# A change to a kernel

A Trainium2 kernel in raw Bass. Each change is traced through the code before it is run; then its result is given, and at the end why.

## The inputs

From the reference program:

~~~python
D_MODEL = 1024
BATCH = 1
SEQ = 2048
DEPTH = 2
EPS = 1e-6
GLA_HEADS = 4
GLA_DK = 64
GLA_DV = 128
GLA_GATE_RANK = 16
GLA_TAU = 16.0
GLA_CHUNK = 64
GLA_WIDTH = GLA_HEADS * GLA_DV
MLA_HEADS = 4
MLA_Q_RANK = 256
MLA_KV_RANK = 128
MLA_NOPE = 128
MLA_ROPE = 64
MLA_V = 128
MLA_QBLOCK = 128
MLA_WIDTH = MLA_HEADS * MLA_V
ROPE_THETA = 10000.0
SG_GROUPS = 8
SG_WIDTH = 2 * D_MODEL
SG_CHUNK = 128
N_EVEN = (DEPTH + 1) // 2
N_ODD = DEPTH // 2
EVEN_SPLITS = (GLA_HEADS * GLA_DK, GLA_HEADS * GLA_DK, GLA_WIDTH, GLA_GATE_RANK, GLA_GATE_RANK, GLA_WIDTH,
               MLA_Q_RANK, MLA_KV_RANK, MLA_ROPE, MLA_WIDTH)
EVEN_IN = sum(EVEN_SPLITS)
ODD_IN = 3 * SG_WIDTH
kernel_name = "hybrid_gla_mla_gmlp_encoder"
_drawn_inputs = setup_inputs
def setup_inputs(seed: int = 0) -> dict:
    key = jax.random.key(seed)
    ks = jax.random.split(key, 32)
    nrm = lambda k, shape, s: jax.random.normal(k, shape, jnp.float32) * s
    gain = lambda k, shape: 1.0 + nrm(k, shape, 0.02)
    D = D_MODEL
    x = nrm(ks[0], (BATCH, SEQ, D), 1.0)
    c = nrm(ks[1], (BATCH, D), 1.0)
    positions = jnp.arange(SEQ, dtype=jnp.int32)[None, :] + jax.random.randint(ks[2], (BATCH, 1), 0, 1024, jnp.int32)
    return {
        "x": x,
        "c": c,
        "positions": positions,
        "w_mod": nrm(ks[3], (DEPTH, D, 3 * D), 0.5 * D ** -0.5),
        "b_mod": nrm(ks[4], (DEPTH, 3 * D), 0.1),
        "g_pre": gain(ks[5], (DEPTH, D)),
        "g_post": gain(ks[6], (DEPTH, D)),
        "w_in_e": nrm(ks[7], (N_EVEN, D, EVEN_IN), D ** -0.5),
        "gla_w_gate_f": nrm(ks[8], (N_EVEN, GLA_GATE_RANK, GLA_HEADS * GLA_DK), GLA_GATE_RANK ** -0.5),
        "gla_b_gate_f": nrm(ks[9], (N_EVEN, GLA_HEADS * GLA_DK), 0.5),
        "gla_w_gate_b": nrm(ks[10], (N_EVEN, GLA_GATE_RANK, GLA_HEADS * GLA_DK), GLA_GATE_RANK ** -0.5),
        "gla_b_gate_b": nrm(ks[11], (N_EVEN, GLA_HEADS * GLA_DK), 0.5),
        "gla_g_norm": gain(ks[12], (N_EVEN, GLA_DV)),
        "mla_g_q": gain(ks[13], (N_EVEN, MLA_Q_RANK)),
        "mla_w_uq": nrm(ks[14], (N_EVEN, MLA_Q_RANK, MLA_HEADS * (MLA_NOPE + MLA_ROPE)), MLA_Q_RANK ** -0.5),
        "mla_g_kv": gain(ks[15], (N_EVEN, MLA_KV_RANK)),
        "mla_w_ukv": nrm(ks[16], (N_EVEN, MLA_KV_RANK, MLA_HEADS * (MLA_NOPE + MLA_V)), MLA_KV_RANK ** -0.5),
        "w_out_e": nrm(ks[17], (N_EVEN, GLA_WIDTH + MLA_WIDTH, D), (GLA_WIDTH + MLA_WIDTH) ** -0.5),
        "w_in_o": nrm(ks[18], (N_ODD, D, ODD_IN), D ** -0.5),
        "sg_g_norm": gain(ks[19], (N_ODD, SG_WIDTH)),
        "sg_b_norm": nrm(ks[20], (N_ODD, SG_WIDTH), 0.02),
        "sg_w_s": nrm(ks[21], (N_ODD, SG_GROUPS, SG_CHUNK, SG_CHUNK), SG_CHUNK ** -0.5),
        "sg_b_s": 1.0 + nrm(ks[22], (N_ODD, SG_GROUPS, SG_CHUNK), 0.1),
        "w_out_o": nrm(ks[23], (N_ODD, SG_WIDTH, D), SG_WIDTH ** -0.5),
    }
def setup_inputs(seed=0):
    import zlib
    import numpy as np
    out = dict(_drawn_inputs(seed))
    spreads = {}
    factors = {'g_pre': 3.381,
     'g_post': 6.079,
     'gla_g_norm': 8.0,
     'mla_g_q': 8.0,
     'mla_g_kv': 8.0,
     'sg_g_norm': 8.0,
     'sg_b_norm': 8.0,
     'sg_b_s': 2.708}
    for name, (base, spread) in spreads.items():
        noise = np.random.default_rng([zlib.crc32(name.encode()), seed]).standard_normal(out[name].shape)
        drawn = base * np.exp(spread * noise) if base else spread * noise
        out[name] = __import__('jax').numpy.asarray(drawn.astype(out[name].dtype))
    for name, factor in factors.items():
        out[name] = (out[name] * factor).astype(out[name].dtype)
    return out
~~~

## The kernel

This version passes the check below. Parts that the changes do not touch are left out, as marked.

~~~python
from contextlib import ExitStack
import numpy as np
import concourse.bass as bass
from concourse import mybir
F32 = mybir.dt.float32
F32R = mybir.dt.float32r
I32 = mybir.dt.int32
ALU = mybir.AluOpType
ACT = mybir.ActivationFunctionType
AX = mybir.AxisListType.X
ds = bass.ds
P = 128
D = 1024
S = 2048
KD = D // P
NT = S // P
NB = S // 512
EPS = 1e-6
TAU = 16.0
GH, DK, DV, RANK = 4, 64, 128, 16
MH, NOPE, ROPE, MV = 4, 128, 64, 128
QR, KVR = 256, 128
# ... lines 23 to 27 left out
SM_SCALE = float(NOPE + ROPE) ** -0.5
# ... lines 29 to 42 left out
def emit(nc, a, out):
# ... lines 44 to 51 left out
    gla_vs = scratch("gla_vs", (NT, P, GH * DV + 2 * DV))
# ... lines 53 to 56 left out
    with ExitStack() as ctx:
# ... lines 58 to 91 left out
        PS = ctx.enter_context(nc.psum_tensor("PS", [P, 8, 512], F32))
# ... lines 93 to 99 left out
        def const_pool(pool):
# ... lines 101 to 103 left out
            pool.memset(eps, EPS).then_inc(s_set, 1)
# ... lines 105 to 190 left out
        def norm_act(act, m):
# ... lines 192 to 202 left out
            else:
                act.wait_ge(s_h32[1], m // 2 + 1)
                act.activation(hTh[:, k, b], nt(l)[:, m % 4, :], ACT.Copy).then_inc(s_hh, 1)
        def norm_pool_front(pool, g):
            for p in range(2):
# ... lines 208 to 210 left out
                pool.tensor_scalar(small[:, r], small[:, c], 1.0 / D, EPS, ALU.mult, ALU.add).then_inc(s_rs, 1)
# ... lines 212 to 236 left out
        def norm_pe(pe, m):
# ... lines 238 to 242 left out
            elif m == 36:
# ... lines 244 to 266 left out
        def tile_block(pe, s, tb, bank, w, normed=None):
            b = slice(tb * 512, (tb + 1) * 512)
            for k in range(KD):
                if normed is not None:
                    pe.wait_ge(s_hl, normed + k + 1)
                pe.matmul(PS[:, bank, :], w[1][:, s, k, :], hTh[:, k, b], start=(k == 0), stop=False)
                pe.matmul(PS[:, bank, :], w[1][:, s, k, :], hTl[:, k, b], start=False, stop=False)
                mm = pe.matmul(PS[:, bank, :], w[2][:, s, k, :], hTh[:, k, b], start=False, stop=(k == KD - 1))
# ... lines 275 to 291 left out
        def proj_evict(act, j):
# ... lines 293 to 296 left out
            act.activation(pev[:, j % 2, :], PS[:, j % 2, :], ACT.Silu if g >= T_GZ else ACT.Copy).then_inc(s_pev, 1)
# ... lines 298 to 304 left out
        def first_split_act(act, g):
            act.wait_ge(s_wr[g], 16)
            act.activation(whi0[:, g, :, :].rearrange("p k c -> p (k c)"), wraw0[:, g, :], ACT.Copy).then_inc(s_whi, 1)
# ... lines 308 to 443 left out
        def gates_dve(dve, i):
            bank = 2 + 2 * (i % 2)
# ... lines 446 to 448 left out
            for u in range(2):
                dve.wait_ge(s_ga, 6 * i + u + 1)
                dve.tensor_scalar(gt2[:, u, :], PS[:, bank + u, :], gb2[:, n:n + 1], 0.0, ALU.add, ALU.min).then_inc(s_gmin, 1)
# ... lines 452 to 547 left out
        def level_pe(pe, y):
# ... lines 549 to 554 left out
            for l in range(NLV + 1):
                o = (l - 1) % (NLV + 1) * HB
                for b in range(2):
                    mine = slice(HB * b, HB * b + HB)
                    its = slice(HB * (1 - b), HB * (2 - b)) if l == 0 else mine
                    for h in range(2):
                        r = slice(DK * h, DK * h + DK)
# ... lines 562 to 584 left out
        def level_across(act, y):
# ... lines 586 to 589 left out
            for b in range(2):
                mine = slice(HB * b, HB * b + HB)
                op = act.activation(l_att[mine, p, :, HB * (1 - b):HB * (2 - b)], PS[mine, 2 + 2 * p:4 + 2 * p, NLV * HB:4 * P],
                                    ACT.Copy)
# ... lines 594 to 598 left out
        vv = at("vv", X0 + 65 * K, [P, GH * DV])
        st = at("st", X0 + 67 * K, [P, 2, 2, DV])
# ... lines 601 to 607 left out
        s_bs = sem("s_bs")
# ... lines 609 to 625 left out
        def back_store_v(sp, n):
            sp.wait_ge(s_bv, n + 1)
            sp.dma_start(gla_vs[NT - 1 - n, :, 0:GH * DV], vv[:, :]).then_inc(s_bvs, 16)
        def back_store_s(sp, n):
            sp.wait_ge(s_bs, 2 + 2 * n)
            sp.dma_start(gla_vs[NT - 1 - n, :, GH * DV:], st[:, n % 2, :, :].rearrange("p h v -> p (h v)")).then_inc(s_bss[n % 2], 16)
# ... lines 632 to 634 left out
        def back_values(act, n):
# ... lines 636 to 639 left out
            act.activation(vv[:, :], PS[:, 7, :], ACT.Copy).then_inc(s_bv, 1)
        def back_start(dve):
            dve.wait_ge(s_gst, 32 * NG)
            dve.wait_ge(s_gtot, 2 * NG + 1)
            dve.memset(st[:, :, :, :], 0.0).then_inc(s_bs, 2)
# ... lines 645 to 653 left out
        def back_state(dve, n):
            dve.wait_ge(s_bc, n + 1)
            dve.wait_ge(s_bs, 2 + 2 * n)
            if n:
                dve.wait_ge(s_bss[(n + 1) % 2], 16 * ((n + 1) // 2))
            for p in range(2):
                dve.scalar_tensor_tensor(st[:, 1 - n % 2, p, :], st[:, n % 2, p, :], gtot[:, 2 + p, NT - 1 - n:NT - n],
                                         PS[:, 6, (2 + p) * DV:(3 + p) * DV], ALU.mult, ALU.add).then_inc(s_bs, 1)
        def back_turn(pe, n):
            pe.wait_ge(s_bk, n + 1)
            if n:
                pe.wait_ge(s_bkT, n)
                pe.wait_ge(s_bv, n)
                pe.wait_ge(s_bs, 2 + 2 * n)
# ... lines 668 to 672 left out
        def back_contribution(pe, n):
            pe.wait_ge(s_bkT, n + 1)
            pe.wait_ge(s_bv, n + 1)
            if n:
                pe.wait_ge(s_bs, 2 + 2 * n)
            for h in range(GH):
                r = slice(DK * (h % 2), DK * (h % 2) + DK)
                mm = pe.matmul(PS[r, 6, (2 + h // 2) * DV:(3 + h // 2) * DV], kfT[:, h * DK:(h + 1) * DK],
                               vv[:, h * DV:(h + 1) * DV], start=True, stop=True)
# ... lines 682 to 827 left out
        m_vs = [at("m_vs%d" % s, M0 + (32 + 8 * s) * K, [P, GH * DV + 2 * DV]) for s in range(4)]
# ... lines 829 to 832 left out
        m_st = at("m_st", M0 + 30 * K, [P, 2, 2, DV])
        m_kT = [at("m_kT%d" % p, M0 + (55 + 8 * p) * K, [P, 2 * P]) for p in range(2)]
# ... lines 835 to 841 left out
        ck32 = at("ck32", M0 + 87 * K, [P, S])
# ... lines 843 to 852 left out
        wqn = at("wqn", M0 + 83 * K, [P, MH, QR])
        wkn = at("wkn", M0 + 190 * K, [P, MH, KVR])
        nst = at("nst", M0 + 159 * K, [P, 2, 512])
        rst = at("rst", M0 + 163 * K, [P, 2, 512])
        rsw = at("rsw", M0 + 167 * K, [P, 2, 512])
        cosb = at("cosb", M0 + 171 * K, [P, 2, 512])
        sinb = at("sinb", M0 + 175 * K, [P, 2, 512])
# ... lines 860 to 870 left out
        mcol = at("mcol", X0 + 69 * K + 576, [P, 8])
        rq2 = at("rq2", M0 + 196 * K + 32, [P, 2, NT])
# ... lines 873 to 880 left out
        s_pkv, E_pkv = s_gmin, 4 * NG
        s_pwh = sem("s_pwh")
        s_pwl, E_pwl = s_ga, 6 * NG
        s_psq = sem("s_psq")
        s_pss = sem("s_pss")
        s_pr = sem("s_pr")
        s_prb = sem("s_prb")
        s_pn = sem("s_pn")
        s_ph = sem("s_ph")
        s_pk = sem("s_pk")
        s_plo = sem("s_plo")
        s_qp = sem("s_qp")
        s_qa = sem("s_qa")
        s_qd = sem("s_qd")
        s_qn = [sem("s_qn0"), sem("s_qn1")]
        s_qr = [sem("s_qr0"), sem("s_qr1")]
        s_ml = [sem("s_ml%d" % s) for s in range(4)]
        s_msx = sem("s_msx")
        s_mqf = sem("s_mqf")
        s_mkf = sem("s_mkf")
        s_mkt = sem("s_mkt")
        s_mkT = sem("s_mkT")
        s_mc = sem("s_mc")
        s_ms = sem("s_ms")
        s_mo = sem("s_mo")
        s_mos = sem("s_mos")
        s_mss = sem("s_mss")
        s_mrr = sem("s_mrr")
        s_mrb = sem("s_mrb")
        s_mor = sem("s_mor")
        s_mgz = sem("s_mgz")
        s_mst = [sem("s_mst0"), sem("s_mst1")]
        s_mzl, E_mzl = s_ll, 16 * NT
        s_mla, E_mla = s_lk, 16 * NT // 2
        s_wqr, E_wqr = s_bl[0], 32 * NT
        s_fold, E_fold = s_bl[1], 16 * NT
        def blk(tb):
            return slice(tb * 512, (tb + 1) * 512)
        Q_COL = {1: 0, 3: 1, 4: 4, 5: 6, 6: 2, 7: 5, 8: 7, 9: 3}
        Q_ORD = {n: o for o, n in enumerate(Q_COL)}
        NOPE_USE, ROT_USE, SWAP_USE = (1, 3, 6, 9), (4, 7), (5, 8)
        LAT_USES = {1: ((0,), (1,)), 2: ((2, 3), (4,)), 3: ((5,), (6, 7)), 4: ((8,), (9,))}
        N_ANG = 11
# ... lines 924 to 931 stand in the diff
            sp.dma_start(cq32[:, :, blk(tb)], projT[T_CQ:T_CQ + 2, :, blk(tb)].rearrange("n p c -> p n c")).then_inc(s_pl[tb % 2], 16)
            sp.dma_start(ck32[:, blk(tb)], projT[T_CKV, :, blk(tb)]).then_inc(s_pl[tb % 2], 16)
        def pos_load(sp, tb):
            if tb:
                sp.wait_ge(s_ang, N_ANG * (tb - 1) + 1)
            sp.dma_start((posi if tb else pos0)[:, :], a["pos"][:, blk(tb)].broadcast_to([P, 512])).then_inc(s_pos, 16)
        def lat_consts(sp):
            sp.dma_start(mcol[:, 0:3], a["cst"][:, C_INVF:C_N]).then_inc(s_rot, 16)
            sp.dma_start(mcol[:, 3:5], a["gq"]).then_inc(s_rot, 16)
            sp.dma_start(mcol[:, 5:6], a["gkv"]).then_inc(s_rot, 16)
        def lat_weights(sp):
            sp.dma_start(wqn[:, :, :], a["wqn"]).then_inc(s_pw, 16)
            sp.dma_start(wkn[:, :, :], a["wkn"]).then_inc(s_pw, 16)
            sp.dma_start(wq[:, :, :], a["wq"]).then_inc(s_wqr, 16)
        def rope_keys(sp, tb):
            if tb:
                sp.wait_ge(s_krl, E_krl + 80 * tb)
            for dst, to, src, n in ((kr32, 0, 0, 64), (kr32, 64, 0, 64), (krs, 0, 32, 32), (krs, 32, 0, 64), (krs, 96, 0, 32)):
                sp.dma_start(dst[to:to + n, blk(tb)], projT[T_GA, O_RKR + src:O_RKR + src + n, blk(tb)]).then_inc(s_krl, 16)
        def nope_store(act, tb, n):
            m = 4 * tb + n
            act.wait_ge(s_qa, m + 1)
            act.dma_start(q_all[:, n * S + tb * 512:n * S + (tb + 1) * 512], nst[:, n % 2, :]).then_inc(s_qn[n % 2], 16)
        def rope_store(sp, tb, r):
            sp.wait_ge(s_qd, 6 * tb + 3 * r + 3)
            for h in range(2):
                c = (2 * r + h) * S + tb * 512
                sp.dma_start(q_rot[:, c:c + 512], rst[h * ROPE:(h + 1) * ROPE, r, :]).then_inc(s_qr[r], 16)
        def lat_sp(sp, t):
            if t in POS_AT:
                pos_load(sp, POS_AT[t])
            if t % 4 == 1 and 0 < t // 4 < NB:
                rope_keys(sp, t // 4)
            if t in (2, 6):
                lat_load(sp, 2 + t // 4)
            for r in range(2):
                if t >= 4 + r and (t - r) % 4 == 0:
                    rope_store(sp, (t - r) // 4 - 1, r)
        def fold_pe(pe):
            pe.wait_ge(s_pw, 32)
            pe.wait_ge(s_mm, NU)
            pe.wait_ge(s_mb, NU)
            for k in range(2):
                for h in range(MH):
                    mm = pe.matmul(PS[:, 3 + 2 * k, h * KVR:(h + 1) * KVR], wqn[:, h, k * P:(k + 1) * P], wkn[:, h, :],
                                   start=True, stop=True)
                mm.then_inc(s_fold, 1)
        def lat_weights_act(act):
            act.wait_ge(s_rot, 48)
            act.wait_ge(s_wqr, E_wqr + 16)
            for k in range(2):
                act.activation(wqh[:, k, 512:], wq[:, k, :], ACT.Identity, bias=zero[:, 0:1], scale=mcol[:, 3 + k:4 + k]).then_inc(s_pwh, 1)
            main_turned(act, 1)
            for k in range(2):
                act.wait_ge(s_fold, E_fold + k + 1)
                act.activation(wqh[:, k, 0:512], PS[:, 3 + 2 * k, :], ACT.Identity, bias=zero[:, 0:1], scale=mcol[:, 3 + k:4 + k]
                               ).then_inc(s_pwh, 1)
        def lat_weights_dve(dve):
            dve.wait_ge(s_rot, 48)
            for k in range(2):
                dve.wait_ge(s_pwh, k + 1)
                dve.scalar_tensor_tensor(wql[:, k, 512:], wq[:, k, :], mcol[:, 3 + k:4 + k], wqh[:, k, 512:].bitcast(F32),
                                         ALU.mult, ALU.subtract).then_inc(s_pwl, 1)
            for k in range(2):
                dve.wait_ge(s_pwh, k + 3)
                dve.scalar_tensor_tensor(wql[:, k, 0:512], PS[:, 3 + 2 * k, :], mcol[:, 3 + k:4 + k], wqh[:, k, 0:512].bitcast(F32),
                                         ALU.mult, ALU.subtract).then_inc(s_pwl, 1)
        def lat_act(act, t):
            tb, ph = t // 4, t % 4
            if ph == 0 and 1 <= tb:
                act.wait_ge(s_krd, E_krd + 4 * (tb - 1) + 3)
                act.activation(krh[:, blk(tb - 1)], kr32[:, blk(tb - 1)], ACT.Copy).then_inc(s_ph, 1)
            if t == 0:
                lat_weights_act(act)
            if ph == 0 and tb < NB:
                act.wait_ge(s_pl[tb % 2], 32 * (tb // 2 + 1))
                if tb:
                    act.wait_ge(s_pss, tb)
                act.activation(sqq[:, :, :], cq32[:, :, blk(tb)], ACT.Square).then_inc(s_psq, 1)
                act.activation(sqk[:, :], ck32[:, blk(tb)], ACT.Square).then_inc(s_psq, 1)
                act.activation(cqh[:, :, blk(tb)], cq32[:, :, blk(tb)], ACT.Copy).then_inc(s_ph, 1)
            if tb < NB and ph == (1 if tb else 2):
                act.wait_ge(s_ang, N_ANG * (tb + 1))
                if tb >= 2:
                    act.wait_ge(s_qd, 6 * (tb - 1))
                    act.wait_ge(s_krd, E_krd + 4 * (tb - 1))
                ang = cosb[:, tb % 2, :] if tb else ang0[:, :]
                act.activation(sinb[:, tb % 2, :], ang, ACT.Sin, scale=mcol[:, 1:2]).then_inc(s_sin, 1)
                act.activation(absb[:, :], ang, ACT.Abs).then_inc(s_sin, 1)
                act.wait_ge(s_sin, E_sin + 3 * tb + 2)
                act.activation(cosb[:, tb % 2, :], absb[:, :], ACT.Sin, bias=mcol[:, 2:3], scale=-1.0).then_inc(s_sin, 1)
            if ph == 3 and tb < NB:
                act.wait_ge(s_pn, tb + 1)
                act.activation(ckh[:, blk(tb)], ck32[:, blk(tb)], ACT.Copy).then_inc(s_ph, 1)
            if t == 5:
                act.wait_ge(s_pkv, E_pkv + 16)
                act.activation(wvh[:, :], wv[:, :], ACT.Copy).then_inc(s_pwh, 1)
        def lat_evict(act, t):
            if 2 <= t:
                m = t - 2
                tb, n = m // 4, NOPE_USE[m % 4]
# ... lines 1033 to 1039 stand in the diff
                lat_weights_dve(dve)
            if ph == 0 and 1 <= tb:
                b = blk(tb - 1)
                dve.wait_ge(s_ph, 3 * tb)
                dve.tensor_tensor(krl[:, b], kr32[:, b], krh[:, b].bitcast(F32), ALU.subtract).then_inc(s_krd, 1)
            if ph == 0 and tb < NB:
                b = blk(tb)
                dve.wait_ge(s_ph, 3 * tb + 1)
                dve.wait_ge(s_psq, 2 * tb + 2)
                dve.tensor_tensor(cql[:, :, b], cq32[:, :, b], cqh[:, :, b].bitcast(F32), ALU.subtract).then_inc(s_plo, 1)
# ... lines 1050 to 1061 stand in the diff
                dve.wait_ge(s_krl, E_krl + 80 * (tb + 1))
                dve.wait_ge(s_sin, E_sin + 3 * tb + 3)
                dve.tensor_tensor(kr32[:, b], kr32[:, b], cosb[:, tb % 2, :], ALU.mult).then_inc(s_krd, 1)
                dve.tensor_tensor(krs[:, b], krs[:, b], sinb[:, tb % 2, :], ALU.mult).then_inc(s_krd, 1)
                dve.wait_ge(s_krd, E_krd + 4 * tb + 2)
                dve.tensor_tensor(kr32[:, b], kr32[:, b], krs[:, b], ALU.add).then_inc(s_krd, 1)
                dve.wait_ge(s_ph, 3 * tb + 2)
                dve.tensor_tensor(ckl[:, b], ck32[:, b], ckh[:, b].bitcast(F32), ALU.subtract).then_inc(s_plo, 1)
            if t == 6:
                dve.wait_ge(s_pwh, 5)
                dve.tensor_tensor(wvl[:, :], wv[:, :], wvh[:, :].bitcast(F32), ALU.subtract).then_inc(s_pwl, 1)
            if 1 <= t <= NT:
                tb, ph = lat_phase(t)
                r = ph - 3
                if r >= 0:
                    n = SWAP_USE[r]
                    dve.wait_ge(s_qp, 8 * tb + Q_ORD[n] + 1)
                    if r:
# ... lines 1080 to 1086 stand in the diff
                    r, n = r + 1, ROT_USE[r + 1]
                    dve.wait_ge(s_qp, 8 * tb + Q_ORD[n] + 1)
# ... lines 1089 to 1095 stand in the diff
            c2 = float(np.float32(np.round((2 * np.pi - c1) * 2 ** 20) / 2 ** 20))
            c3 = float(np.float32(2 * np.pi - c1 - c2))
            lim = float(np.nextafter(np.float32(np.pi), np.float32(0)))
            ang = cosb[:, tb % 2, :] if tb else ang0[:, :]
            turn, mturned = (turns, mturn) if tb >= 2 else (turns0, mturn0)
            if k == 0:
                pool.wait_ge(s_pos, E_pos + 16 * (tb + 1))
                if tb >= 2:
                    pool.wait_ge(s_qd, 6 * (tb - 1))
                    pool.wait_ge(s_krd, E_krd + 4 * (tb - 2) + 2)
                pool.tensor_copy(ang, (posi if tb else pos0)[:, :]).then_inc(s_ang, 1)
                return
            pool.wait_ge(s_ang, N_ANG * tb + k)
            if k == 1:
                pool.wait_ge(s_rot, 48)
                pool.tensor_tensor(ang, ang, mcol[:, 0:1].broadcast_to([P, 512]), ALU.mult).then_inc(s_ang, 1)
            elif k == 2:
                pool.tensor_scalar(turn[:, :], ang, float(1 / (2 * np.pi)), magic, ALU.mult, ALU.add).then_inc(s_ang, 1)
            elif k == 3:
                pool.tensor_scalar(turn[:, :], turn[:, :], -magic, None, ALU.add).then_inc(s_ang, 1)
            elif k == N_ANG - 1:
                pool.tensor_scalar(ang, ang, lim, -lim, ALU.min, ALU.max).then_inc(s_ang, 1)
            elif k % 2 == 0:
                pool.tensor_scalar(mturned[:, :], turn[:, :], -(c1, c2, c3)[k // 2 - 2], None, ALU.mult).then_inc(s_ang, 1)
            else:
                pool.tensor_tensor(ang, ang, mturned[:, :], ALU.add).then_inc(s_ang, 1)
        def lat_pool(pool, t):
            if t >= 2:
                tb, part = (t + 2) // 4, (t + 2) % 4
                if tb < NB and part < 3:
                    for k in range(4 * part, min(4 * part + 4, N_ANG)):
                        lat_angle(pool, tb, k)
            if t % 4 == 1 and t // 4 < NB:
                tb = t // 4
                r = rq2[:, :, 4 * tb:4 * tb + 4]
                pool.wait_ge(s_pr, 2 * tb + 2)
                pool.tensor_tensor(r, r, negh[:, 0:8].rearrange("p (a b) -> p a b", a=2), ALU.pow).then_inc(s_pk, 1)
        def lat_pe(pe, t, part):
            if not 1 <= t <= NT:
# ... lines 1135 to 1151 stand in the diff
                        tok = slice(u * P, (u + 1) * P)
                        for k in range(2):
                            pe.matmul(bank[:, u:u + 1], sqq[:, k, tok], ones[:, 0:1], start=(k == 0), stop=(k == 1))
                        mm = pe.matmul(bank[:, 4 + u:5 + u], sqk[:, tok], ones[:, 0:1], start=True, stop=True)
                    mm.then_inc(s_pss, 1)
                elif n == 2:
                    pe.wait_ge(s_pk, tb + 1)
                    for u in range(4):
                        mm = pe.matmul(bank[:, u * P:(u + 1) * P], rq2[:, 1, 4 * tb + u:4 * tb + u + 1].broadcast_to([P, P]),
                                       ident[:, :], start=True, stop=True)
                    mm.then_inc(s_prb, 1)
                else:
                    if n == 1:
                        if tb == 0:
                            pe.wait_ge(s_pwl, E_pwl + 4)
                        pe.wait_ge(s_plo, 2 * tb + 1)
                    c = slice(Q_COL[n] * P, (Q_COL[n] + 1) * P)
                    for k in range(2):
                        pe.matmul(bank, wqh[:, k, c], cqh[:, k, blk(tb)], start=(k == 0), stop=False)
                        pe.matmul(bank, wqh[:, k, c], cql[:, k, blk(tb)], start=False, stop=False)
                        mm = pe.matmul(bank, wql[:, k, c], cqh[:, k, blk(tb)], start=False, stop=(k == 1))
                    mm.then_inc(s_qp, 1)
# ... lines 1174 to 1180 stand in the diff
            for u in range(2):
                sp.wait_ge(s_las[u], 16 * (t + 1))
            sp.dma_start(attT[t % 4][:, :, :], gla_a[t, :, :, :]).then_inc(s_mla[t % 4], 16)
        def main_vs(sp, t):
            sp.wait_ge(s_bvs, 16 * (NT - t))
            sp.wait_ge(s_bss[(NT - 1 - t) % 2], 16 * ((NT - 1 - t) // 2 + 1))
            sp.dma_start(m_vs[t % 4][:, :], gla_vs[t, :, :]).then_inc(s_mla[t % 4], 16)
        def main_factors(act, t):
            s, p = t % 4, t % 2
            act.wait_ge(s_ml[s], 16 * (t // 4 + 1))
            if t >= 2:
                act.wait_ge(s_mqf, 2 * (t - 1))
                act.wait_ge(s_mkf, t - 1)
            act.activation(m_x[p][:, 0, :, :], m_fe[s][:, 0], ACT.Exp, scale=1.0 / TAU).then_inc(s_msx, 1)
            for h in range(2):
                act.activation(m_x[p][:, 1, h, :], m_fe[s][:, 1, h, :], ACT.Exp, bias=gtots[:, 2 + h, t:t + 1],
                               scale=-1.0 / TAU).then_inc(s_msx, 1)
                act.activation(m_x[p][:, 2, h, :], m_fe[s][:, 0, h, :], ACT.Exp, bias=gtots[:, h, t:t + 1],
                               scale=-1.0 / TAU).then_inc(s_msx, 1)
        def main_sp(sp):
            def load(t):
                if t >= 4:
                    sp.wait_ge(s_mo, t - 3)
                    sp.wait_ge(s_mc, t - 3)
                main_fk(sp, t)
                main_vs(sp, t)
                main_att(sp, t)
            def load_z(t):
                if t >= 4:
                    sp.wait_ge(s_mgz, t - 3)
                sp.dma_start(m_z[t % 4][:, :, :], chnk[t, :, C_Z:C_Z + 4, :]).then_inc(s_mzl[t % 4], 16)
            def store(t):
                sp.wait_ge(s_mgz, t + 1)
                sp.dma_start(mixT[0:GH, :, t * P:(t + 1) * P].rearrange("h p c -> p h c"), og[:, t % 2, :, :]
                             ).then_inc(s_mst[t % 2], 16)
            lat_load(sp, 0)
            level_store(sp, NU - 2)
            for j in (NBLK - 2, NBLK - 1):
                stored(sp, j)
            load_z(0)
            load(2)
            level_store(sp, NU - 1)
            pos_load(sp, 1)
# ... lines 1224 to 1253 left out
        def main_turned(act, t):
# ... lines 1255 to 1257 left out
            act.activation(m_kT[t % 2][:, :], PS[:, 6, 0:2 * P], ACT.Copy).then_inc(s_mkT, 1)
# ... lines 1259 to 1263 left out
                act.activation(osq[:, :], PS[:, o_bank(t), :], ACT.Square).then_inc(s_mos, 1)
            def normed(t):
                act.wait_ge(s_mrr, 2 * t + 2)
                if t:
                    act.wait_ge(s_mrb, t)
                for h in range(GH):
                    op = act.activation(onr[:, h * P:(h + 1) * P], PS[:, o_bank(t), h * P:(h + 1) * P], ACT.Identity,
                                        bias=zero[:, 0:1], scale=ocol[:, t % 2, h:h + 1])
                op.then_inc(s_mor, 1)
            for t in range(NT + 2):
                if 1 < t < NT:
                    main_turned(act, t)
                if t == 0:
                    for y in range(NU - 2, NU):
                        level_across(act, y)
                lat_evict(act, t)
                if 1 <= t <= NT:
                    squares(t - 1)
                if t >= 2:
                    nope_store(act, (t - 2) // 4, (t - 2) % 4)
                if t and t + 1 < NT:
                    main_factors(act, t + 1)
                if 1 <= t <= NT:
                    normed(t - 1)
                lat_act(act, t)
        def main_dve(dve):
            dve.wait_ge(s_pb, 8 + NBLK)
            dve.memset(m_st[:, 0, :, :], 0.0).then_inc(s_gm, 1)
            dve.tensor_scalar(ggn[:, :], ggn[:, :], float(DK) ** -0.5, None, ALU.mult).then_inc(s_gm, 1)
            dve.wait_ge(s_gm, 8)
            def q_states(t):
                s = t % 4
                dve.wait_ge(s_msx, t * 5 + 5)
                if t >= 2:
                    dve.wait_ge(s_mo, t - 1)
                for e in range(2):
                    r = slice(DK * e, DK * e + DK)
                    dve.tensor_tensor(qf[t % 2][r, :, e:GH:2, :],
                                      m_kq[s][r, :, 1].unsqueeze(1).broadcast_to([DK, 2, 2, P]),
                                      m_x[t % 2][r, 0:2], ALU.mult).then_inc(s_mqf, 1)
            def state(t):
                dve.wait_ge(s_mc, t + 1)
                if t:
                    dve.wait_ge(s_mo, t)
# ... lines 1308 to 1314 stand in the diff
                    dve.wait_ge(s_mor, t - 1)
                dve.tensor_reduce(ocol[:, t % 2, :], osq[:, :].rearrange("p (h c) -> p h c", h=GH), AX, ALU.add).then_inc(s_mss, 1)
                dve.wait_ge(s_mss, t + 1)
                dve.tensor_scalar(ocol[:, t % 2, :], ocol[:, t % 2, :], 1.0 / (DK * DV), EPS, ALU.mult, ALU.add
                                  ).then_inc(s_mrr, 1)
            def gated(t):
                dve.wait_ge(s_mrb, t + 1)
                dve.wait_ge(s_mzl[t % 4], E_mzl + 16 * (t // 4 + 1))
                if t >= 2:
                    dve.wait_ge(s_mst[t % 2], 16 * (t // 2))
                dve.scalar_tensor_tensor(og[:, t % 2, :, :].rearrange("p h c -> p (h c)"), PS[:, n_bank(t), :], ggn[:, 0:1],
                                         m_z[t % 4][:, :, :].rearrange("p h c -> p (h c)"), ALU.mult, ALU.mult).then_inc(s_mgz, 1)
            q_states(0)
            for y in range(NU - 2, NU):
                level_sums(dve, y)
            for t in range(NT + 2):
                if 1 <= t <= NT:
                    mean(t - 1)
                if t >= 2:
                    gated(t - 2)
                if t + 1 < NT:
                    q_states(t + 1)
                if t < NT - 1:
                    state(t)
                lat_dve(dve, t)
        def main_pool(pool):
            def k_state(t):
                pool.wait_ge(s_msx, t * 5 + 5)
                if t >= 2:
                    pool.wait_ge(s_mkt, t - 1)
                pool.tensor_tensor(m_kf[:, t % 2, :, :], m_kq[t % 4][:, :, 0], m_x[t % 2][:, 2, :, :], ALU.mult).then_inc(s_mkf, 1)
            def rstd(t):
                pool.wait_ge(s_mrr, 2 * t + 1)
                pool.tensor_tensor(ocol[:, t % 2, :], ocol[:, t % 2, :], negh[:, 0:GH], ALU.pow).then_inc(s_mrr, 1)
            k_state(0)
            for t in range(NT + 2):
                if 1 <= t <= NT:
                    rstd(t - 1)
                if t + 1 < NT:
                    k_state(t + 1)
                lat_pool(pool, t)
                if t == NT - 1:
                    for u in range(2):
                        query_split(pool, u, 0, u, False)
        def main_pe(pe):
            pe.wait_ge(s_bkT, NT)
            pe.wait_ge(s_bv, NT)
            pe.sem_inc(s_mla[0], 16)
            def turn(t):
                pe.wait_ge(s_mkf, t + 1)
                if t:
                    pe.wait_ge(s_mkT, t)
                for p in range(2):
                    mm = pe.transpose(PS[:, 6, p * P:(p + 1) * P], m_kf[:, t % 2, p, :], ident[:, :])
                mm.then_inc(s_mkt, 1)
            def contribution(t):
                pe.wait_ge(s_mkT, t + 1)
# ... lines 1372 to 1381 stand in the diff
                s = t % 4
                pe.wait_ge(s_mqf, 2 * t + 2)
                if t:
                    pe.wait_ge(s_ms, 2 * t)
                if t < 2:
                    pe.wait_ge(s_gm, 8)
                    pe.wait_ge(s_pev, NBLK - 1 + t)
                    pe.wait_ge(s_bs, 2 * NT)
                if t >= 2:
                    pe.wait_ge(s_mor, t - 1)
                vals = m_vs[s] if t else vv
                for h in range(GH):
                    o = PS[:, o_bank(t), h * P:(h + 1) * P]
                    back = m_vs[s][:, (GH + h // 2) * DV:(GH + 1 + h // 2) * DV] if t else st[:, (NT - 1) % 2, h // 2, :]
                    pe.matmul(o, attT[s][:, h, :], vals[:, h * DV:(h + 1) * DV], start=True, stop=False)
                    pe.matmul(o, qf[t % 2][:, 0, h, :], m_st[:, t % 2, h // 2, :], start=False, stop=False)
                    mm = pe.matmul(o, qf[t % 2][:, 1, h, :], back, start=False, stop=True)
# ... lines 1399 to 1407 stand in the diff
                    mm = pe.transpose(PS[:, n_bank(t), h * P:(h + 1) * P], onr[:, h * P:(h + 1) * P], ident[:, :])
                mm.then_inc(s_mrb, 1)
            turn(0)
            level_pe(pe, NU - 1)
            for t in range(NT + 1):
                if t < NT:
                    contribution(t)
                lat_pe(pe, t, 0)
                if t < NT:
                    outputs(t)
                if t == 0:
                    turn(1)
                    fold_pe(pe)
                if t + 1 < NT and t:
                    turn(t + 1)
                lat_pe(pe, t, 1)
                if t:
                    turned_out(t - 1)
        mvh = at("mvh", M0, [P, MH, S], F32R)
        mvl = at("mvl", M0 + 32 * K, [P, MH, S], F32R)
        pb_ = at("pb_", M0 + 111 * K, [P, 2, S])
        pt = at("pt", M0 + 127 * K, [P, NT, 2, 2 * P], F32R)
        dgh = at("dgh", M0 + 64 * K, [P, 2, P], F32R)
        dgl = at("dgl", M0 + 65 * K, [P, 2, P], F32R)
        qraw = at("qraw", M0 + 68 * K, [P, 2, 2, P])
        qsl = at("qsl", M0 + 76 * K, [P, 2, 3, P], F32R)
        diag = at("diag", M0 + 168 * K, [P, 2, P])
        mzt = at("mzt", M0 + 169 * K, [P, 2 * P])
        ost = at("ost", M0 + 170 * K, [P, 2 * P])
        mx4 = at("mx4", M0 + 171 * K, [P, 2, 4])
        rs4 = at("rs4", M0 + 171 * K + 32, [P, 2, 4])
        mx1 = at("mx1", M0 + 171 * K + 64, [P, 2])
        nm = at("nm", M0 + 171 * K + 96, [P, 2])
        rsm = at("rsm", M0 + 171 * K + 128, [P, 2])
        rinv = at("rinv", M0 + 171 * K + 160, [P, 2])
        macc1 = at("macc1", M0 + 172 * K, [P, 3 * D])
        mw1 = at("mw1", M0 + 184 * K, [P, 2, 512])
        maccg = at("maccg", M0 + 159 * K, [P, D])
        s_kp = sem("s_kp")
        s_kh = sem("s_kh")
        s_kl = sem("s_kl")
        def piece_pe(pe, n):
            if n >= 2:
                pe.wait_ge(s_kl, n - 1)
            bank, tok = PS[:, 6 + n % 2, :], slice(n * P, (n + 1) * P)
            pe.matmul(bank, ckh[:, tok], wvh[:, :], start=True, stop=False)
            pe.matmul(bank, ckl[:, tok], wvh[:, :], start=False, stop=False)
            pe.matmul(bank, ckh[:, tok], wvl[:, :], start=False, stop=True).then_inc(s_kp, 1)
        def piece_act(act, n):
            act.wait_ge(s_kp, n + 1)
            act.activation(mvh[:, :, n * P:(n + 1) * P], PS[:, 6 + n % 2, :].rearrange("p (h c) -> p h c", h=MH), ACT.Copy
# ... lines 1459 to 1511 left out
        def mod1_pe(pe):
# ... lines 1513 to 1515 left out
            for bank, src in ((1, macc1[:, 2 * D:2 * D + 512]), (2, macc1[:, 2 * D + 512:]), (3, maccg[:, 0:512])):
                mm = pe.matmul(PS[:, bank, :], ones[:, :], src, start=True, stop=True)
# ... lines 1518 to 1520 left out
        def mod1_end(dve):
            mod_end(dve, 1)
            for bank, m, j in ((1, 1, 0), (2, 1, 1), (3, 0, 0), (4, 0, 1)):
                g = gate[:, m, j * 512:(j + 1) * 512]
                if bank == 4:
                    dve.wait_ge(s_mps, 3)
                dve.tensor_tensor(g, PS[:, bank, :], g, ALU.mult).then_inc(s_mod, 1)
        def attn_pe(pe):
            def scores(h, N, u, banks):
                pe.wait_ge(s_q, N * 3 + 9)
                for b in banks:
                    pe.wait_ge(s_exp, N * 4 + b + 1)
                    o, c = PS[:, b, :], blk(b)
# ... lines 1534 to 1563 left out
            def step(h, i):
# ... lines 1565 to 1568 left out
                for u in range(2):
# ... lines 1570 to 1580 left out
                    if opening and u == 0:
# ... lines 1582 to 1587 left out
                        pe.wait_ge(s_mgz, NT)
# ... lines 1589 to 1615 left out
            pe.wait_ge(s_qa, 4 * NB)
            pe.wait_ge(s_qd, 6 * NB)
# ... lines 1618 to 1631 left out
        def attn_act(act):
            def exps(N, i, u, b):
# ... lines 1634 to 1636 left out
                act.activation(pb_[:, u, blk(b)], PS[:, b, :], ACT.Exp, bias=nm[:, u:u + 1],
                               scale=rq2[:, 0, ds(i * 2 + u, 1)], accum_out=rs4[:, u, b:b + 1]).then_inc(s_exp, 1)
            def his(N, J, u, c):
                act.wait_ge(s_T, N * 4 + c + 9)
                act.wait_ge(s_O, J * 4 + (c + 1 if u == 0 else 4))
                act.activation(pt[:, 4 * c:4 * c + 4, 0, u * P:(u + 1) * P], PS[:, 4 + c % 2, :].rearrange("p (k q) -> p k q", k=4),
                               ACT.Copy).then_inc(s_hi, 1)
# ... lines 1644 to 1679 left out
            act.wait_ge(s_qa, 4 * NB)
# ... lines 1681 to 1685 left out
        def attn_dve(dve):
            def maximum(N, i, u, b):
                dve.wait_ge(s_S, N * 4 + b + 9)
                dve.tensor_reduce(mx4[:, u, b:b + 1], PS[:, b, :], AX, ALU.max).then_inc(s_nm, 1)
                if b == 3:
# ... lines 1691 to 1693 left out
                    dve.tensor_scalar(nm[:, u:u + 1], mx1[:, u:u + 1], rq2[:, 0, ds(i * 2 + u, 1)], -1.0, ALU.mult, ALU.mult
# ... lines 1695 to 1766 left out
        def query_split(pool, N, I, u, used=True):
# ... lines 1768 to 1797 left out
        def attn_sp(sp):
# ... lines 1799 to 1812 left out
            def step(h, i, last):
# ... lines 1814 to 1820 left out
                elif h:
# ... lines 1822 to 1931 left out
        def out_act_w(act, l, k):
            o, c = O_W[l], o_c(l, k)
            act.wait_ge(s_owr[c % 2], 32 * (c // 2 + 1))
            act.activation(o["h"][:, k, :], o["wr"][:, c % 2, :], ACT.Copy).then_inc(s_owh, 1)
        def out_act_g(act, l, k):
# ... lines 1937 to 1940 left out
            act.activation(o["gh"][:, c % 2, :], o["gr"][:, c % 2, :], ACT.Copy).then_inc(s_ofh, 1)
# ... lines 1942 to 1946 left out
        def out_act(act, l, between=None, after=None):
# ... lines 1948 to 1956 left out
            def split(t, i, u):
# ... lines 1958 to 1963 left out
                act.activation(o["fh"][:, u, :, :], o["f"][:, u % OF[l], :, :], ACT.Copy).then_inc(s_ofh, 1)
            def squares(t, i, u, bank=None):
# ... lines 1966 to 1968 left out
                b = 4 * u if bank is None else bank
# ... lines 1970 to 2020 left out
        def out_dve(dve, l, between=None, after=None):
# ... lines 2022 to 2024 left out
            def tile(t, i, u, bank=None):
                n, b = NT * l + t, 4 * u if bank is None else bank
# ... lines 2027 to 2140 left out
        def v_act_split(act, n):
            act.wait_ge(s_vr, n * 16 + 16)
            for k in range(KD):
                act.wait_ge(s_vk, n * KD + k + 1)
                act.activation(vsh[:, k, :], vsr[:, k, :], ACT.Copy).then_inc(s_vhi, 1)
# ... lines 2146 to 2217 left out
        def v_pool(pool):
            pool.wait_ge(s_vs, NT)
            pool.tensor_scalar(vrs[:, :], vmv[:, :, 1], EPS, None, ALU.add).then_inc(s_vs, 1)
            pool.wait_ge(s_vs, NT + 1)
            pool.tensor_tensor(vrs[:, :], vrs[:, :], negh[:, 0:NT], ALU.pow).then_inc(s_vs, 1)
        def v_pe(pe):
            def tile(n, p):
# ... lines 2225 to 2227 left out
                for k in range(KD):
# ... lines 2229 to 2238 left out
                    elif k == KD - 1:
# ... lines 2240 to 2287 left out
        s_wcl, E_wcl = s_ms, 2 * NT - 2
# ... lines 2289 to 2295 left out
        s_zme, E_zme = s_mgz, NT
# ... lines 2297 to 2305 left out
        def cnt(j, per, add=0):
# ... lines 2307 to 2373 left out
        def part_hi(act, m):
# ... lines 2375 to 2381 left out
            act.activation(h_tile(hTh, idx, kk), tile[:, :], ACT.Copy).then_inc(s_hch, 1)
# ... lines 2383 to 2394 left out
        def pair_load(sp, j, ahead, wait=True, ns=range(4)):
# ... lines 2396 to 2417 left out
        def pair_hi(act, j, ahead, k):
# ... lines 2419 to 2429 left out
            act.activation(w_part(k, 0), W_SRC[k], ACT.Copy).then_inc(s_wch, 1)
# ... lines 2431 to 2513 left out
        def uz_act(act):
            for k in range(2, 7):
                pair_hi(act, (0, 0, 0), 0, k)
            def unit(j):
# ... lines 2518 to 2534 left out
                act.activation(zu2[:, :], PS[:, 2 + u, :], ACT.Copy).then_inc(s_zp, 1)
# ... lines 2536 to 2634 left out
        def uz_pe(pe):
            def product(j, k):
                h, i, u = j
                bank = (2 + u, 4, 5, 6, 5, 6, 2 + u)[k]
# ... lines 2639 to 2644 left out
                elif k == 1:
                    pe.wait_ge(s_zu, E_zu + cnt(j, 2, -1))
                elif k == 2:
                    pe.wait_ge(s_zc21, E_zc21 + cnt(j, 1))
                elif k == 3:
                    pe.wait_ge(s_zc12, E_zc12 + cnt(j, 1))
                elif k == 4:
                    pe.wait_ge(s_zu, E_zu + cnt(j, 2, 2))
                elif k == 5:
# ... lines 2654 to 2656 left out
                o = PS[:, bank, :]
# ... lines 2658 to 2695 left out
        def last_evicted(pe, t):
            if t == 0:
                pe.wait_ge(s_zme, E_zme + 2 * NU_)
            elif t == 1:
                pe.wait_ge(s_zg, E_zg + 2 * NU_)
            elif t == 2:
# ... lines 2702 to 2781 left out
def lay_out(x, c, positions, w_mod, b_mod, g_pre, g_post, w_in_e, gla_w_gate_f, gla_b_gate_f,
# ... lines 2783 to 2804 left out
    wuq, wukv = mla_w_uq[0].reshape(QR, MH, NOPE + ROPE), mla_w_ukv[0].reshape(KVR, MH, NOPE + MV)
# ... lines 2806 to 2838 left out
~~~

## The check

Each version is built for the chip and then run in the instruction-level simulator with its race detector on. The run must end, and the outputs must be finite and agree with the reference within bounds. A version can fail by a data race, a semaphore race, a deadlock, NaN or inf, wrong values, a read of memory that it has not written, or a refusal by the build. The simulator fills memory that was never written with NaN and refuses most reads of bytes that still belong to an earlier tile. The race detector takes semaphore waits and drains, with what follows from them, as order. Queue order serves between TensorE's matmuls and transposes, except in the row-tile case below; on another engine it does not order a compute instruction's write after an earlier compute instruction's read, whatever the distance. It also counts as data races, when nothing orders them, two engines on one PSUM bank and 32-partition quadrant, reads included; two matmuls from different row tiles of one tiling mode into one bank and quadrant; and two Pool instructions in which different Q7 cores both read or both write the same 16 partitions, the cores being counted from each operand's start partition. A wait on an engine's compute instruction covers its earlier compute instructions. Most reads of SBUF or PSUM bytes last written under another tensor's name are refused, padding included.

## Change 1, to the kernel above

~~~diff
--- before.py
+++ after.py
@@ -924,8 +924,18 @@
         POS_AT = {3: 2, 7: 3}
         def lat_phase(t):
             return (t - 1) // 4, (t - 1) % 4 + 1
-        def l_bank(n):
-            return 4 + n % 2
+        def l_bank(tb, n):
+            return (4, 5, 7, 3)[(10 * tb + n) % 4]
+        def lat_read(pe, g):
+            tb, n = divmod(g, 10)
+            if n == 0:
+                pe.wait_ge(s_pr, 2 * tb + 2)
+            elif n == 2:
+                pe.wait_ge(s_pn, tb + 1)
+            elif n in NOPE_USE:
+                pe.wait_ge(s_qa, 4 * tb + NOPE_USE.index(n) + 1)
+            else:
+                pe.wait_ge(s_qd, 6 * tb + {4: 1, 5: 2, 7: 4, 8: 5}[n])
         def lat_load(sp, tb):
             if tb >= 2:
                 sp.wait_ge(s_pl[tb % 2], 32)
@@ -1033,7 +1043,7 @@
                 act.wait_ge(s_qp, 8 * tb + Q_ORD[n] + 1)
                 if m >= 2:
                     act.wait_ge(s_qn[m % 2], 16 * (m // 2))
-                act.activation(nst[:, m % 2, :], PS[:, l_bank(n), :], ACT.Copy).then_inc(s_qa, 1)
+                act.activation(nst[:, m % 2, :], PS[:, l_bank(tb, n), :], ACT.Copy).then_inc(s_qa, 1)
         def lat_dve(dve, t):
             tb, ph = t // 4, t % 4
             if t == 0:
@@ -1050,12 +1060,12 @@
             if ph == 1 and tb < NB:
                 r = slice(4 * tb, 4 * tb + 4)
                 dve.wait_ge(s_pss, tb + 1)
-                dve.tensor_scalar(rq2[:, 0, r], PS[:, l_bank(0), 0:4], 1.0 / QR / SM_SCALE ** 2, EPS / SM_SCALE ** 2, ALU.mult,
+                dve.tensor_scalar(rq2[:, 0, r], PS[:, l_bank(tb, 0), 0:4], 1.0 / QR / SM_SCALE ** 2, EPS / SM_SCALE ** 2, ALU.mult,
                                   ALU.add).then_inc(s_pr, 1)
-                dve.tensor_scalar(rq2[:, 1, r], PS[:, l_bank(0), 4:8], 1.0 / KVR, EPS, ALU.mult, ALU.add).then_inc(s_pr, 1)
+                dve.tensor_scalar(rq2[:, 1, r], PS[:, l_bank(tb, 0), 4:8], 1.0 / KVR, EPS, ALU.mult, ALU.add).then_inc(s_pr, 1)
             if ph == 2 and tb < NB:
                 dve.wait_ge(s_prb, tb + 1)
-                dve.scalar_tensor_tensor(ck32[:, blk(tb)], ck32[:, blk(tb)], mcol[:, 5:6], PS[:, l_bank(2), :], ALU.mult, ALU.mult
+                dve.scalar_tensor_tensor(ck32[:, blk(tb)], ck32[:, blk(tb)], mcol[:, 5:6], PS[:, l_bank(tb, 2), :], ALU.mult, ALU.mult
                                          ).then_inc(s_pn, 1)
             if ph == 3 and tb < NB:
                 b = blk(tb)
@@ -1080,7 +1090,7 @@
                         dve.wait_ge(s_qd, 6 * tb + 3)
                     elif tb:
                         dve.wait_ge(s_qd, 6 * tb)
-                    dve.tensor_tensor(rsw[:, r, :], PS[:, l_bank(n), :], sinb[:, tb % 2, :], ALU.mult).then_inc(s_qd, 1)
+                    dve.tensor_tensor(rsw[:, r, :], PS[:, l_bank(tb, n), :], sinb[:, tb % 2, :], ALU.mult).then_inc(s_qd, 1)
                     dve.wait_ge(s_qd, 6 * tb + 3 * r + 2)
                     dve.tensor_tensor(rst[:, r, :], rst[:, r, :], rsw[:, r, :], ALU.add).then_inc(s_qd, 1)
                 if 0 <= r + 1 < 2:
@@ -1089,7 +1099,7 @@
                     if tb:
                         dve.wait_ge(s_qr[r], 32 * tb)
                     dve.wait_ge(s_sin, E_sin + 3 * tb + 3)
-                    dve.tensor_tensor(rst[:, r, :], PS[:, l_bank(n), :], cosb[:, tb % 2, :], ALU.mult).then_inc(s_qd, 1)
+                    dve.tensor_tensor(rst[:, r, :], PS[:, l_bank(tb, n), :], cosb[:, tb % 2, :], ALU.mult).then_inc(s_qd, 1)
         def lat_angle(pool, tb, k):
             magic = float(np.float32(1.5 * 2 ** 23))
             c1 = 6.28125
@@ -1135,17 +1145,9 @@
                 return
             tb, ph = lat_phase(t)
             for n in LAT_USES[ph][part]:
-                bank = PS[:, l_bank(n), :]
-                if n == 0 and tb:
-                    pe.wait_ge(s_qd, 6 * tb - 1)
-                elif n in (1, 3, 5, 8):
-                    pe.wait_ge(s_qa, 4 * tb + (1, 3, 5, 8).index(n))
-                elif n == 2:
-                    pe.wait_ge(s_pr, 2 * tb + 2)
-                elif n == 4:
-                    pe.wait_ge(s_pn, tb + 1)
-                elif n in (6, 7, 9):
-                    pe.wait_ge(s_qd, 6 * tb + {6: 1, 7: 2, 9: 4}[n])
+                bank = PS[:, l_bank(tb, n), :]
+                if 10 * tb + n >= 4:
+                    lat_read(pe, 10 * tb + n - 4)
                 if n == 0:
                     pe.wait_ge(s_psq, 2 * tb + 2)
                     for u in range(4):
@@ -1174,7 +1176,7 @@
         def o_bank(t):
             return t % 2
         def n_bank(t):
-            return 2 + t % 2
+            return 2
         def main_fk(sp, t):
             sp.dma_start(m_in[t % 4].rearrange("p a b d c -> p (a b d) c"), chnk[t, :, C_CUM:C_V, :]).then_inc(s_ml[t % 4], 16)
         def main_att(sp, t):
@@ -1308,7 +1310,7 @@
                     dve.wait_ge(s_ms, 2 * t)
                 for p in range(2):
                     dve.scalar_tensor_tensor(m_st[:, 1 - t % 2, p, :], m_st[:, t % 2, p, :], gtot[:, p, t:t + 1],
-                                             PS[:, 7, p * DV:(p + 1) * DV], ALU.mult, ALU.add).then_inc(s_ms, 1)
+                                             PS[:, 6, (2 + p) * DV:(3 + p) * DV], ALU.mult, ALU.add).then_inc(s_ms, 1)
             def mean(t):
                 dve.wait_ge(s_mos, t + 1)
                 if t >= 2:
@@ -1372,10 +1374,12 @@
                 pe.wait_ge(s_mla[t % 4], E_mla + 32 * (t // 4 + 1))
                 if t:
                     pe.wait_ge(s_ms, 2 * t)
+                else:
+                    pe.wait_ge(s_bs, 2 * NT)
                 vals = m_vs[t % 4] if t else vv
                 for h in range(GH):
                     r = slice(DK * (h % 2), DK * (h % 2) + DK)
-                    mm = pe.matmul(PS[r, 7, h // 2 * DV:(h // 2 + 1) * DV], m_kT[t % 2][:, h * DK:(h + 1) * DK],
+                    mm = pe.matmul(PS[r, 6, (2 + h // 2) * DV:(3 + h // 2) * DV], m_kT[t % 2][:, h * DK:(h + 1) * DK],
                                    vals[:, h * DV:(h + 1) * DV], start=True, stop=True)
                 mm.then_inc(s_mc, 1)
             def outputs(t):
@@ -1399,9 +1403,9 @@
                 mm.then_inc(s_mo, 1)
             def turned_out(t):
                 pe.wait_ge(s_mor, t + 1)
-                if t >= 2:
-                    pe.wait_ge(s_mgz, t - 1)
-                elif t == 0:
+                if t:
+                    pe.wait_ge(s_mgz, t)
+                else:
                     pe.wait_ge(s_mm, NU)
                     pe.wait_ge(s_mb, NU)
                 for h in range(GH):
~~~

### Trace

1. The hunks in order, no judgement.
 - `l_bank(tb, n)` becomes `(4, 5, 7, 3)[(10 * tb + n) % 4]`; a helper `lat_read` waits on `s_pr`, `s_pn`, `s_qa` or `s_qd`.
 - `lat_evict` (ACT): the bank argument only.
 - `lat_dve`, three hunks: the bank argument for `rq2`, `ck32`, `rsw` and `rst`.
 - `lat_pe`: the old per-`n` waits go; `lat_read(pe, g - 4)` comes in for g = 10·tb + n >= 4.
 - `n_bank` becomes constant 2.
 - `state` (DVE): reads PSUM bank 6 columns 256:512 instead of bank 7 columns 0:256.
 - `contribution` (PE): writes bank 6 columns 256:512; at t = 0 it also waits `s_bs >= 2 * NT`.
 - `turned_out` (PE): waits `s_mgz >= t` for every t >= 1; t = 0 keeps `s_mm`, `s_mb`.

2. Latent ring, first trips. g = 0 (t = 1, bank 4), 1 (t = 1, bank 5), 2 and 3 (t = 2, banks 7 and 3), 4 (t = 2 part 1, bank 4 again). The g = 4 use waits for the read of g = 0, `s_pr >= 2`, which is both `rq2` reads. g = 5 waits `s_qa >= 1` (n = 1), g = 6 waits `s_pn >= 1`, g = 7 waits `s_qa >= 2`, g = 8 waits `s_qd >= 1`, g = 9 `s_qd >= 2`, g = 11 `s_qd >= 4`, g = 12 `s_qd >= 5`.
 DVE's increments of `s_qd` in one block: t = 2 makes 1 (n = 4); t = 3 makes 2 (n = 5), 3 (the add) and 4 (n = 7); t = 4 makes 5 (n = 8) and 6. The map `{4: 1, 5: 2, 7: 4, 8: 5}` agrees. Every reader of the slot is covered.

3. Can those waits hang? g = 10 (PE t = 5) needs `s_qa >= 3`, made by `lat_evict` at ACT t = 4 from n = 6, issued at PE t = 3. g = 13 (PE t = 6) needs `s_qa >= 4`, from ACT t = 5. g = 8 (PE t = 4) needs DVE t = 2. The last, g = 39 (t = 16), needs g = 35, `s_qd >= 18 + 2 = 20`, made at DVE t = 15. Each source lies in an earlier iteration, so no cycle shows here.

4. New tenants of banks 3 and 7. `fold_pe` writes banks 3 and 5 (`3 + 2 * k`). Their readers are ACT (`s_pwh`) and DVE (`s_pwl`). The first latent use of bank 5 is n = 1, tb = 0, which waits `s_pwl >= E_pwl + 4` ahead of its matmuls; g = 3 in bank 3 follows on the same queue. DVE's `s_pwl` increments follow `s_pwh`, so ACT's reads are covered too. Bank 7 previously held back values read by ACT; `pe.wait_ge(s_bv, NT)` opens `main_pe`. Closed.

5. `n_bank` constant 2. `turned_out(t)` overwrites bank 2, last read by `gated(t - 1)`, which increments `s_mgz` to t. The wait `s_mgz >= t` matches. DVE reaches `gated(t - 1)` at its iteration t + 1, after `mean(t)`, which needs `outputs(t)` from PE iteration t; `turned_out(t)` is at the end of PE iteration t + 1. `gated(t - 1)` needs `s_mrb >= t` from PE iteration t. No cycle.

6. Bank 6 at entry. `turn(0)` transposes into bank 6 columns 0:256. The back pass's state reads of bank 6 on DVE end with `s_bs = 2·NT = 32`; its other DVE reads there raise `s_bkT`, and `main_pe` opens with `pe.wait_ge(s_bkT, NT)`. `back_turn(15)` already waits `s_bs >= 2 + 30 = 32`, and main_pe is later on PE. `contribution(0)` waits it again. Closed.

7. Bank 6 in the main loop now has three users: `turn` writes (PE, columns 0:256), `main_turned` reads (ACT, columns 0:256), and `contribution` writes with `state` reads (PE and DVE, columns 256:512). All cover 128 partitions, hence all quadrants. The Trainium skill's PSUM page says disjoint columns of one bank and quadrant still collide between two engines, so semaphores must guard by bank and quadrant.
 - `contribution(t)` against `main_turned(t)`: `s_mkT >= t + 1`. Ordered.
 - `contribution(t)` against `state(t - 1)`: `s_ms >= 2 * t`. Ordered.
 - `turn(t + 1)` against `main_turned(t)`: `s_mkT >= t + 1`. Ordered.
 - `turn(t + 1)` against `state(t)`: does anything order them?

8. Take t = 1. PE order: `contribution(1)`, `lat_pe(1, 0)`, `outputs(1)`, `turn(2)`. `state(1)` on DVE waits `s_mc >= 2` and `s_mo >= 1`, `s_ms >= 2`, then reads bank 6 and raises `s_ms` to 3 and 4. PE's waits before `turn(2)`:
 - `lat_pe(1, 0)`: n = 0, g = 0, no ring wait; `s_psq >= 2` from ACT's `lat_act(0)`.
 - `outputs(1)`: `s_mqf >= 4` (from `q_states(1)`, DVE iteration 0), `s_ms >= 2` (`state(0)` only), `s_gm`, `s_pev`, `s_bs`.
 - `turn(2)`: `s_mkf >= 3` and `s_mkT >= 2`.

9. Could `s_mkf` or `s_mkT` carry the order indirectly? `s_mkf = 3` is Pool's `k_state(2)`, after `rstd(0)` (`s_mrr >= 1`, from DVE `mean(0)`, which precedes `state(1)` on DVE), `s_msx >= 15` and `s_mkt >= 1`. `s_msx = 15` comes from ACT `main_factors(2)`, which waits `s_mqf >= 2` and `s_mkf >= 1`; before it in ACT iteration 1 stands `squares(0)`, whose wait is partly left out, concerning tile 0's outputs. `s_mkT = 2` is `main_turned(1)`, issued inside `lat_weights_act`. Its waits are left out, but they cannot include `state(1)`: `contribution(1)` itself waits `s_mkT >= 2` and `state(1)` waits for `contribution(1)`, which would be a cycle. So no printed path reaches from `state(1)` to `turn(2)`.

10. The middle trip t = 8: `outputs(8)` waits `s_ms >= 16`, i.e. `state(7)`; `lat_pe(8, 0)` (tb = 1, n = 8, g = 18) waits for g = 14, `s_qd >= 7`, made at DVE t = 6. `turn(9)` again precedes any wait for `s_ms >= 18`. The last such pair is `turn(15)` with `state(14)`. The t = 0 pair, `turn(1)` with `state(0)`, also lacks an `s_ms` wait in `turn`. The pattern recurs on every trip, without any dependence on timing for the missing edge.

11. A second pair: `main_turned(t)` (ACT read) against `state(t - 1)` (DVE read), both in bank 6. The start of `main_turned` is left out, so that pair is not decided; the finding of step 9 does not need it. In the back pass, the comparable `back_turn` does wait `s_bs >= 2 + 2 * n` before its work, while `turn` here has no `s_ms` wait at all.

12. Weighing: the ring, `n_bank` and entry waits hold. The forecast is a PSUM bank conflict in bank 6: PE's transposes of `turn(t + 1)` against DVE's read in `state(t)`, unordered from the first trips. No deadlock or unwritten read precedes it in the printed lines, so a data race should be reported first.

Verdict before the run: it fails with a data race (chance of passing: 4 in 100).

### Result

The version failed with a data race.

~~~text
PsumBankConflict: PSUM bank conflict (core 0): DVE READ(PS) and the earlier PE WRITE(PS) both use PSUM bank 6, partitions 0-31, and nothing orders them: the earlier instruction is PE instruction #3280 and engine DVE is only synchronized with PE instructions through #3266.
Prior Instruction I-15490 :  PE Matmult out=[dt.float32@PS_set+3200:[[4096, 128], [1, 128]]] in=[dt.float32@ident_49_set:[[128, 128], [1, 128]], dt.float32@m_kf_115_set+384:[[512, 128], [1, 128]]] start_tensor_calc=True stop_tensor_calc=True is_transpose=True tile_size=(128, 128) tile_position=(0, 0)  update:S[s_mkt]++1
Current Instruction I-8910 : DVE TensorScalarPtr wait:S[s_mc]>=1 out=[dt.float32@m_st_116_set+256:[[512, 128], [1, 128]]] in=[dt.float32@m_st_116_set:[[512, 128], [1, 128]], dt.float32@gtot_75_set:[[64, 128], [1, 1]], dt.float32@PS_set+3328:[[4096, 128], [1, 128]]] op0=AluOpType.mult reverse0=False op1=AluOpType.add reverse1=False apply_transpose=False is_tensor_scalar_addr=False is_scalar_tensor_tensor=True is_tensor_tensor_scan=False negate_second_output=False  update:S[s_ms]++1
~~~

## Trying a fix

Steps 7 and 10 found this fault: `PS_set+3200` with `m_kf_115_set+384` is the second transpose of `turn(1)`, PE #3280. The DVE read at `PS_set+3328`, waiting `s_mc`, is `state(0)`, synchronized through #3266. `turn(t)` must wait for both reads of `state(t - 1)`.

~~~diff
--- before.py
+++ after.py
@@ -1367,4 +1367,5 @@
                 if t:
                     pe.wait_ge(s_mkT, t)
+                    pe.wait_ge(s_ms, 2 * t)
                 for p in range(2):
                     mm = pe.transpose(PS[:, 6, p * P:(p + 1) * P], m_kf[:, t % 2, p, :], ident[:, :])
~~~

`s_ms` reaches `2 * t` after `state(t - 1)`, so every later transpose follows both reads; `turn(15)` needs 30, which `state(14)` supplies. That state needs only `contribution(14)`, `outputs(13)` and earlier DVE work, so no cycle shows. The left-out start of `main_turned`, likely a wait on `s_mkt`, would then order ACT's read too. The remaining risk is left-out waits at the entry to attention, whose banks 3, 6 and 7 changed users. Chance of passing: 85 in 100.

The patched version passed the check.

The run confirms the cause. The patch cures the fault with the one missing wait and keeps every part of the change, bank 7's release included. It gives up the overlap of `turn(t + 1)` with `state(t)`, and with `gated(t - 2)` and `q_states(t + 1)`, which stand before it on DVE. The forecast's word on `main_turned` guesses at left-out lines. No run tested the change's other hunks alone, and the patched version was not run on a chip.

## Why change 1 failed

The rule, stated by the check and the Trainium skill's PSUM page, goes by bank and 32-partition quadrant, not by column. Before the change `state` read bank 7, apart from the transposes in bank 6, and `contribution(t)` waited `s_ms >= 2 * t` before it overwrote that bank.

On a chip. A chip is exposed too: the page measured TensorE writes against VectorE reads in one bank and quadrant raising `PSUM_COLLISION`, disjoint columns included. Whether these two overlap in time is not run.

The trace in hindsight. Steps 7 to 10 decided it. Step 8 worked the pair at t = 1; the message names the t = 0 pair, which step 10 listed.

Step 3 is false in "Each source lies in an earlier iteration": g = 7 on PE at t = 3 waits `s_qa >= 2`, made by `lat_evict` on ACT at t = 3 (m = 1, n = 3), the same iteration; g = 17 at t = 7 likewise. That eviction reads a product issued on PE at t = 2, so this wait adds no cycle by itself.

Steps 9 and 11 touched left-out lines. Step 11's doubt, `main_turned(t)` against `state(t - 1)`, is not settled by the message. In the patched version `turn(t)` waits for `state(t - 1)`, and `main_turned(t)` likely waits for `turn(t)`, which would order that pair too.

To carry over. When an accumulator moves into a PSUM bank that another engine pair already uses, check every cross-engine pair in that bank and quadrant, even at disjoint columns; here the transposes waited for their own reader but not for the state's reader.
